# A change to a kernel

A Trainium2 kernel in Tile. Each change is traced through the code before it is run; then its result is given, and at the end why.

## The inputs

From the reference program:

~~~python
D_MODEL = 2048
BATCH = 1
SEQ = 256
DEPTH = 1
HEAD_DIM = 64
Q_BLOCK = 128
RMS_EPS = 1e-6
MASK_VALUE = -1e30
ALIBI_MAX_EXP = 8.0
FOX_HEADS = 7
NSA_HEADS = 8
NSA_KV_GROUPS = 2
NSA_CMP_LEN = 32
NSA_CMP_STRIDE = 16
NSA_SEL_BLOCK = 64
NSA_TOP_N = 16
NSA_WINDOW = 512
NSA_FORCE_SCORE = 1e4
DIL_CONFIGS = ((128, 1), (512, 4), (2048, 16))
DIL_HEADS_PER_GROUP = 3
DIL_HEADS = DIL_HEADS_PER_GROUP * len(DIL_CONFIGS)
DIFF_HEADS = 4
DIFF_QK_DIM = 64
DIFF_V_DIM = 2 * DIFF_QK_DIM
MIX_WIDTH = (FOX_HEADS + NSA_HEADS + DIL_HEADS) * HEAD_DIM + DIFF_HEADS * DIFF_V_DIM
D_FF = ((8 * D_MODEL + 3 * 256 - 1) // (3 * 256)) * 256
NSA_KV = NSA_KV_GROUPS * HEAD_DIM
N_IN = sum(w for _, w in IN_SPLITS)
CHUNK = 64
N_MEM = 256
NORM_EPS = 1e-6
NEG_INF = -1e30
A_HEADS = 8
A_HEAD_DIM = 128
A_WIDTH = A_HEADS * A_HEAD_DIM
A_LEFT_CHUNKS = 8
A_BAND = (A_LEFT_CHUNKS + 1) * CHUNK
REL_CLIP = 128
B_HEADS = 16
B_HEAD_DIM = 64
B_WIDTH = B_HEADS * B_HEAD_DIM
DECAY_LORA = 64
def setup_inputs(seed=0):
    out = dict(first_inputs(seed))
    for name, value in second_inputs(seed + 1).items():
        if name != "x":
            out[name + "_2"] = value
    return out
def setup_inputs(seed=0):
    import zlib
    import numpy as np
    out = dict(_drawn_inputs(seed))
    spreads = {}
    factors = {'norm_mix_g': 8.0,
     'norm_ffn_g': 7.757,
     'fox_f_bias': 3.138,
     'nsa_cmp_pos': 6.67,
     'diff_lambda': 3.861,
     'diff_subln_g': 8.0,
     'a_q_g_2': 8.0,
     'a_k_g_2': 8.0,
     'b_mu_w_2': 64.0,
     'b_k_k_2': 64.0,
     'b_k_a_2': 11.862,
     'b_ln_b_2': 22.434,
     'mem_norm_g_2': 8.0,
     'c_q_g_2': 8.0,
     'c_k_g_2': 8.0,
     'a_rel_bias_2': 8.0,
     'b_w2_2': 5.679,
     'b_ln_w_2': 4.788}
    for name, (base, spread) in spreads.items():
        noise = np.random.default_rng([zlib.crc32(name.encode()), seed]).standard_normal(out[name].shape)
        drawn = base * np.exp(spread * noise) if base else spread * noise
        out[name] = jnp.asarray(drawn.astype(out[name].dtype))
    for name, factor in factors.items():
        out[name] = (out[name] * factor).astype(out[name].dtype)
    return out
~~~

## The kernel

This version passes the check below. Parts that the changes do not touch are left out, as marked.

~~~python
import heapq
from collections import deque
from contextlib import ExitStack
import numpy as np
import concourse.bass as bass
import concourse.tile as tile
from concourse import mybir
from concourse._compat import with_exitstack
F32 = mybir.dt.float32
F32R = mybir.dt.float32r
AF = mybir.ActivationFunctionType
OP = mybir.AluOpType
AX = mybir.AxisListType
PSUM = bass.MemoryType.PSUM
D = 2048
S = 256
NT = D // 128
N_IN = 5919
D_FF = 5632
N2 = 16512
NEG = -1e30
EM05 = float(np.exp(-0.5))
FOX_Q, FOX_K, FOX_V = 0, 448, 896
NSA_Q, CMP_K, CMP_V, SLC_K, SLC_V, WIN_K, WIN_V = 1351, 1863, 1991, 2119, 2247, 2375, 2503
DIL_Q, DIL_K, DIL_V = 2655, 3231, 3807
DIF_Q, DIF_K, DIF_V = 4383, 4895, 5407
def shape_constants():
# ... lines 28 to 31 left out
    def table(slope, ok):
        return np.where(ok, -np.float32(slope) * dist, np.float32(NEG)).astype(np.float32)
    def slopes(n):
        return (2.0 ** (-8.0 * np.arange(1, n + 1) / n)).astype(np.float32)
    tabs = [table(0.0, causal)]
    tabs += [table(s, causal) for s in slopes(8)]
    for h, s in enumerate(slopes(9)):
        win, dil = ((128, 1), (512, 4), (2048, 16))[h // 3]
        tabs.append(table(s, causal & (dist % dil == 0) & (dist <= win)))
    tabs += [table(s, causal) for s in slopes(4)]
    tabs = np.stack(tabs)
# ... lines 43 to 45 left out
    cons["ident"] = np.eye(128)
    cons["ones"] = np.ones((128, 128))
    cons["bones"] = (c64[:, None] == c64[None, :])
    cons["anti"] = np.eye(128)[::-1]
    same = c64[:, None] == c64[None, :]
# ... lines 51 to 56 left out
    for b in (16, 32):
        lm.append((s64[:, None] // (2 * b) == t64[None, :] // (2 * b))
                  & (s64[:, None] // b % 2 == 0) & (t64[None, :] // b % 2 == 1))
    cons["lmask"] = np.concatenate(lm, 1)
    cons["qeye"] = np.tile(np.eye(16).reshape(1, 256), (128, 1))
# ... lines 62 to 65 left out
    cons["vmask"] = (i[:, None] // 16 == np.arange(8)[None, :])
    ctab = np.full((128, 2, 8, 16), NEG)
    cm = np.zeros((128, 2, 16))
    for qt in range(2):
        tq = qt * 128 + np.arange(128)
        dc = (tq[:, None] - (np.arange(15) * 16 + 31)[None, :]).astype(np.float32)
        for h, s in enumerate(slopes(8)):
            ctab[:, qt, h, :15] = np.where(dc >= 0, -s * dc, NEG)
        cm[:, qt, :15] = dc >= 0
    cons["ctab"] = ctab.reshape(128, 256)
    cons["cmask"] = cm.reshape(128, 32)
    out, off = [], {}
    for phase in PHASES:
        cols, parts = 0, []
        for k in phase:
            v = np.asarray(cons[k], np.float32)
            off[k] = (cols, v.shape[1])
            cols += v.shape[1]
            parts.append(v)
        out.append(np.ascontiguousarray(np.concatenate(parts, 1), np.float32))
    return tabs, out, off
PHASES = (("ident", "ones", "bones", "anti"),
          ("trif", "vmask", "ctab", "cmask"),
          ("sel7",),
          ("tri", "gmask", "lmask"),
          ("qeye",))
TABS, CONST, COFF = shape_constants()
BUFS = {"q": 12, "dt": 6, "e": 8, "pt": 4, "tab": 3, "b2": 3, "tq": 1}
SLOTS = 52
WB = {"W": 3, "Wh": 3, "Wl": 3}
AT = {"fox": 8, "nsa": 10, "dil": 8, "diff": 4, "pre": 4, "solve": 20, "a": 5, "c": 2}
ADA_START = ((0, 4), (1, 5), (2, 6), (3, 7))
ADA_FIRST = 4
XS_AT = 2
EARLY = [[(FOX_Q, 128), (FOX_Q + 128, 128)], [(FOX_K, 128), (FOX_K + 128, 128)],
         [(FOX_Q + 256, 128), (FOX_K + 256, 128)],
         [(FOX_Q + 384, 64), (DIL_Q + 512, 64), (FOX_K + 384, 64), (DIL_K + 512, 64)],
         [(CMP_K, 128), (CMP_V, 128)],
         [(NSA_Q, 64), (NSA_Q + 256, 64), (NSA_Q + 64, 64), (NSA_Q + 320, 64)],
         [(NSA_Q + 128, 64), (NSA_Q + 384, 64), (NSA_Q + 192, 64), (NSA_Q + 448, 64)],
         [(SLC_K, 128), (WIN_K, 128)],
         [(DIL_Q, 128), (DIL_Q + 128, 128)], [(DIL_K, 128), (DIL_K + 128, 128)],
         [(DIL_Q + 256, 128), (DIL_Q + 384, 128)], [(DIL_K + 256, 128), (DIL_K + 384, 128)]]
AHEAD = (0, 4, 2, 0)
ADA_RATE = 1.4
RATES = (0.5, 0.8, 0.8, 0.8, 1.0)
SUMMED = (14, 14)
NARROW = {"start"}
HEADS = (0, 1, 2, 3, 4, 5, 7, 11, 8, 12, 9, 13, 10, 14, 15, 18, 16, 19, 17, 20, 21, 22, 6, 23)
ROWS = {"w_out": np.concatenate([np.arange(64 * h, 64 * h + 64) for h in HEADS] + [np.arange(1536, 2048)])}
class Tiles:
    def __init__(self, n, make):
        self.n, self.make, self.made = n, make, {}
    def __len__(self):
        return self.n
    def __getitem__(self, k):
        if k not in self.made:
            self.made[k] = self.make(k)
        return self.made[k]
class Build:
    def __init__(self, ctx, tc, I, out):
        self.tc, self.nc, self.I, self.out = tc, tc.nc, I, out
        P = lambda name, bufs, **k: ctx.enter_context(tc.tile_pool(name=name, bufs=bufs, **k))
# ... lines 129 to 133 left out
        self.pd = P("pdense", 4, space=PSUM)
        self.pp = P("pside", 4, space=PSUM)
        self.dp = P("dram", 1, space=bass.MemoryType.DRAM)
        self.todo, self.seq = [], 0
        self.bg, self.credit, self.rate, self.chunks = deque(), 0.0, 0.0, 0
        self.C = {}
        self.packed = {w: [[], 0] for w in WEIGHTS}
        self.at = 0
        self.active = []
        self.parts = {}
        self.sq = {}
        self.turn = 0
    def slot(self, shape=(128, 512), dt=F32):
        return self.sp.tile(list(shape), dt, name="s", tag="s")
    def tmp(self, shape=(128, 256), tag="q"):
        return self.tp.tile(list(shape), F32, name=tag, tag=tag, bufs=BUFS[tag])
    def pin(self, ins):
        self.tc.keep_in_program_order(ins)
    def tiny(self, n, p=128):
        t = self.yp.tile([128, 32], F32, name="y", tag="y")
        return t[:p, :n]
    def ps(self, name="ps"):
        return self.pp.tile([128, 512], F32, name="ps", tag="p")
    def mm(self, out, lhsT, rhs, start=True, stop=True):
        self.nc.tensor.matmul(out, lhsT, rhs, start=start, stop=stop)
    def tr(self, out, in_, p0=0):
        n = in_.shape[0]
        self.nc.tensor.transpose(out, in_, self.ident[p0:p0 + n, p0:p0 + n])
    def load(self, dst, src):
        self.pin(self.nc.sync.dma_start(dst, src))
    def rsqrt(self, out, x, t):
        v = self.nc.vector
        self.nc.scalar.activation(out, x, AF.Abs_reciprocal_sqrt)
        v.scalar_tensor_tensor(t, out, -0.5, out, op0=OP.mult, op1=OP.mult)
        v.tensor_tensor(t, t, x, op=OP.mult)
        v.scalar_tensor_tensor(out, t, 1.5, out, op0=OP.add, op1=OP.mult)
    def split(self, out, src):
        self.nc.scalar.copy(out[:, :256], src)
        self.nc.vector.tensor_tensor(out[:, 256:], src, out[:, :256], op=OP.subtract)
    def split_scaled(self, src, g):
        x = self.slot(dt=F32R)
        self.nc.scalar.activation(x[:, :256], src, AF.Copy, scale=g)
        self.nc.vector.scalar_tensor_tensor(x[:, 256:], src, g, x[:, :256], op0=OP.mult, op1=OP.subtract)
        return x
    def total(self, ps):
        if self.narrow:
            return ps[:, :256]
        t = self.tmp(tag="dt")
        self.nc.scalar.copy(t, ps[:, 256:512])
        self.nc.vector.tensor_tensor(t, ps[:, :256], t, op=OP.add)
        return t
    def comb(self, ps, out, scale=1.0):
        nc = self.nc
        if self.narrow:
            nc.scalar.activation(out, ps[:, :256], AF.Copy, scale=scale)
        elif scale == 1.0:
            t = self.tmp(tag="dt")
            nc.scalar.copy(t, ps[:, 256:512])
            nc.vector.tensor_tensor(out, ps[:, :256], t, op=OP.add)
        else:
            t = self.tmp(tag="dt")
            nc.scalar.activation(t, ps[:, 256:512], AF.Copy, scale=scale)
            nc.vector.scalar_tensor_tensor(out, ps[:, :256], scale, t, op0=OP.mult, op1=OP.add)
    def later(self, n, fn):
        self.seq += 1
        heapq.heappush(self.todo, (self.at + n, self.seq, fn))
    def begin(self, fn):
        self.active.append(fn())
        self.advance(self.active[-1])
    def advance(self, task):
        if next(task, self) is self:
            self.active.remove(task)
    def step(self):
        self.at += 1
        for task in list(self.active):
            self.advance(task)
        while self.todo and self.todo[0][0] <= self.at:
            self.begin(heapq.heappop(self.todo)[2])
    def drain(self):
        while self.todo or self.active:
            self.step()
    def wait(self, ready):
        while not ready():
            yield
    def trickle(self, rate):
        self.credit += rate
        while self.credit >= 1 and self.bg:
            self.credit -= 1
            self.bg.popleft()()
        if not self.bg:
            self.credit = 0
    def settle(self, n):
        while self.chunks < n:
            self.bg.popleft()()
    def piece(self, w, row0, segs, k0, nk, ncols):
        nc = self.nc
        W = self.wp.tile([128, 1024], F32, name="W", bufs=WB["W"])
        Wh = self.wp.tile([128, 1024], F32R, name="Wh", bufs=WB["Wh"])
        Wl = self.wp.tile([128, 1024], F32R, name="Wl", bufs=WB["Wl"])
        nc.sync.dma_start(W[:, :nk * ncols], self.pack(w, row0 + k0 * 128, nk, segs))
        n = nk * ncols
        nc.scalar.copy(Wh[:, :n], W[:, :n])
        nc.vector.tensor_tensor(Wl[:, :n], W[:, :n], Wh[:, :n], op=OP.subtract)
        r = lambda t: t[:, :n].rearrange("p (k c) -> p k c", k=nk)
        return r(Wh), r(Wl)
    def whole(self, w, row0, segs, k0, nk, ncols):
        name = ("W", "Wh", "Wl")[self.turn % 3]
        self.turn += 1
        W = self.wp.tile([128, 1024], F32, name=name, bufs=WB[name])
        self.nc.sync.dma_start(W[:, :nk * ncols], self.pack(w, row0 + k0 * 128, nk, segs))
        return W[:, :nk * ncols].rearrange("p (k c) -> p k c", k=nk)
    def unit_b(self, X, w, segs, evacs, row0=0, full=False):
        nb = len(evacs)
        K = len(X)
        first, part = self.parts.pop((w, tuple(segs)), (0, None))
        if part is not None:
            evacs = [self.add_part(part[:, b * 256:b * 256 + 256], evacs[b]) for b in range(nb)]
        ps = [self.pd.tile([128, 512], F32, name="pd", tag="pd") for _ in range(nb)]
        kp = 1024 // (128 * nb)
        for k0 in range(first, K, kp):
            nk = min(kp, K - k0)
            if full:
                W = self.whole(w, row0, segs, k0, nk, 128 * nb)
            else:
                Wh, Wl = self.piece(w, row0, segs, k0, nk, 128 * nb)
            tiles = [(b, k0 + j, slice(b * 128, b * 128 + 128), j) for b in range(nb) for j in range(nk)]
            for b, k, c, j in tiles:
                if full:
                    self.mm(ps[b][:, :256], W[:, j, c], X[k], k == 0, k == K - 1)
                elif self.narrow:
                    self.mm(ps[b][:, :256], Wh[:, j, c], X[k][:, :256], k == first, False)
                    self.mm(ps[b][:, :256], Wh[:, j, c], X[k][:, 256:], False, False)
                else:
                    self.mm(ps[b], Wh[:, j, c], X[k], k == first, False)
            for b, k, c, j in () if full else tiles:
                self.mm(ps[b][:, :256], Wl[:, j, c], X[k][:, :256], False, k == K - 1)
            if k0 + nk == K:
                for b in range(nb):
                    evacs[b](ps[b])
            self.trickle(self.rate)
            self.step()
    def ahead(self, X, w, segs):
        part = self.slot()
        copy = lambda b: lambda ps: self.nc.scalar.copy(part[:, b * 256:b * 256 + 256], ps[:, :256])
        self.unit_b(X, w, segs, [copy(0), copy(1)])
        self.parts[w, tuple(segs)] = len(X), part
    def add_part(self, part, evac):
        def f(ps):
            self.nc.vector.tensor_tensor(ps[:, :256], ps[:, :256], part, op=OP.add)
            evac(ps)
        return f
    def unit_a(self, X, w, segs, n, evac, full=False):
        K = len(X)
        ps = [self.pd.tile([128, 512], F32, name="pd", tag="pd") for _ in range(2)]
        kp = 1024 // n
        for k0 in range(0, K, kp):
            nk = min(kp, K - k0)
            if full:
                W = self.whole(w, 0, segs, k0, nk, n)
# ... lines 293 to 308 left out
    def pack(self, w, row0, nk, segs, flip=False):
        cols = sum(n for _, n in segs)
        off = self.packed[w][1]
        self.packed[w][0].append((row0, nk, tuple(segs), flip))
        self.packed[w][1] += 128 * nk * cols
        return self.I[w][off:off + 128 * nk * cols].rearrange("(p c) -> p c", p=128)
    def setup(self):
        nc, I = self.nc, self.I
        con = self.cp.tile([128, CONST[0].shape[1]], F32, name="con")
        nc.sync.dma_start(con, I["const0"])
        self.C.update({k: con[:, o:o + n] for k, (o, n) in COFF.items() if k in PHASES[0]})
        self.ident = self.C["ident"]
        self.ones = self.C["ones"]
    def consts(self, n):
        w = CONST[n].shape[1]
        for a in range(0, w, 512):
            t = self.slot()
            b = min(a + 512, w)
            self.load(t[:, :b - a], self.I[f"const{n}"][:, a:b])
            for k in PHASES[n]:
                o, c = COFF[k]
                if a <= o < b:
                    self.C[k] = t[:, o - a:o - a + c]
    def ada_setup(self):
# ... lines 333 to 335 left out
        nc.scalar.activation(t, c, AF.Tanh, scale=0.5)
        nc.vector.scalar_tensor_tensor(t, t, 1.0, c, op0=OP.add, op1=OP.mult)
        self.cact = self.cp.tile([128, 16], F32, name="cact")
        nc.vector.tensor_scalar(self.cact, t, 0.5, None, op0=OP.mult)
        self.mod = self.cp.tile([128, 96], F32, name="mod")
        crow = self.tmp((128, 2, 1024), tag="tq")
        self.crow = [crow[:, a] for a in range(2)]
        for a in range(4):
# ... lines 344 to 347 left out
            p = self.ps()
            self.mm(p, self.ones, d)
            nc.scalar.copy(self.crow[a // 2][:, a % 2 * 512:a % 2 * 512 + 512], p)
    def ada_queue(self, chunks):
        for group in chunks:
            st = {n: {} for n in group}
            for k in range(8):
                for n in group:
                    self.bg.append(lambda n=n, k=k, st=st: self.ada_piece(n, k, st[n]))
    def ada_done(self, n, p):
        self.nc.vector.tensor_tensor(self.mod[:, 4 * n:4 * n + 4], p, self.adab[:, 4 * n:4 * n + 4], op=OP.add)
        self.chunks += 1
    def ada_piece(self, n, k, st):
# ... lines 361 to 364 left out
        W = self.tmp((128, 1024), tag="b2")
        self.load(W, self.pack("ada_w", half * 1024, 8, [(f * 128, 128)], True))
        nc.vector.scalar_tensor_tensor(W, W, 1.0, self.crow[half], op0=OP.mult, op1=OP.mult, accum_out=acc[:, k:k + 1])
        if k == 7:
            a = acc.rearrange("p (f x) -> p f x", x=2)
# ... lines 370 to 372 left out
    def load_feat(self, src):
        ts = []
        for j in range(8):
            t = self.slot()
            self.load(t, src[j])
            ts.append(t)
        return ts
    def feat_rstd(self, ts):
        nc, v = self.nc, self.nc.vector
        acc = None
# ... lines 383 to 397 left out
    def column(self, r, name):
        p = self.ps()
        o = self.cp.tile([128, 2], F32, name=name)
        for t in range(2):
            self.mm(p[:, t:t + 1], r[0:1, t * 128:t * 128 + 128], self.ones[0:1, 0:1])
        self.nc.vector.tensor_copy(o, p[:, :2])
        return o
    def start(self):
        self.narrow = "start" in NARROW
        nc, I = self.nc, self.I
        self.setup()
        w = PARW
        cols = self.cp.tile([128, w], F32, name="cols")
# ... lines 411 to 413 left out
        self.V = o = {}
        at = 192
# ... lines 416 to 424 left out
        def scaled(k):
            x = half(pairs, k)
            nc.scalar.activation(x, half(mem, k), AF.Copy, scale=par[:, 80 + k:81 + k])
            return x
        X = Tiles(NT, scaled)
# ... lines 430 to 432 left out
        v.tensor_scalar(o["aqg"], o["aqg"], 128.0 ** -0.5, None, op0=OP.mult)
        v.tensor_scalar(o["cqg"], o["cqg"], 1.0 / 16.0, None, op0=OP.mult)
        v.tensor_scalar(o["subln"], o["subln"], 1.0 - 0.2, None, op0=OP.mult)
        self.ka1 = self.cp.tile([128, 8], F32, name="ka1")
        v.tensor_scalar(self.ka1, o["ka"], -1.0, 1.0, op0=OP.mult, op1=OP.add)
        self.mk_d = self.dp.tile([8, 128, 256], F32, name="mk_d")
        self.mv_d = self.dp.tile([2, 128, 1024], F32, name="mv_d")
# ... lines 440 to 463 left out
        def mv_evac(n):
            def f(t, ps):
                y = self.slot()
                nc.scalar.activation(y, ps, AF.Copy, scale=rm[:, t:t + 1])
                nc.gpsimd.dma_start(self.mv_d[t][:, n * 512:(n + 1) * 512], y)
            return f
# ... lines 470 to 479 left out
        A = self.tiny(16)
# ... lines 481 to 497 left out
    def scores(self, heads):
        nc, v = self.nc, self.nc.vector
        ps = [self.ps() for _ in heads]
        for lo, hi, q0 in ((0, 256, 128), (256, 384, 0)):
# ... lines 502 to 508 left out
        for p, (_, _, tab, _) in zip(ps, heads):
# ... lines 510 to 521 left out
        return out
    def weigh(self, e, f):
        for a, (lo, hi) in enumerate(((0, 256), (256, 384))):
            self.nc.scalar.activation(e[:, lo:hi], e[:, lo:hi], AF.Copy, scale=f[:, a:a + 1])
    def pt(self, e):
        p = self.ps()
        self.tr(p[:, 0:128], e[:, 256:384])
        self.tr(p[:, 128:256], e[:, 0:128])
        self.tr(p[:, 256:384], e[:, 128:256])
        t = self.tmp((128, 384), tag="pt")
        self.nc.scalar.copy(t, p[:, :384])
        return t
    def pv(self, heads, start=True, stop=True):
        for o, v0, v1, t in heads:
            self.mm(o, v0, t[:, 0:256], start, False)
        for o, v0, v1, t in heads:
            self.mm(o[:, 128:256], v1, t[:, 256:384], False, stop)
    def halves(self, p, heads):
        return [p[64 * a:64 * a + 64, :256] for a in range(len(heads))]
    def table(self, n):
        t = self.tmp((128, 256), tag="tab")
        self.load(t, self.I["tabs"][n])
        return t
    def put(self, t, ps, rows=slice(0, 128)):
        if self.O[t] is None:
            self.O[t] = self.slot(dt=F32R)
        o = self.O[t][rows]
        self.nc.scalar.copy(o[:, :256], ps[rows, :256])
        self.nc.vector.tensor_tensor(o[:, 256:], ps[rows, :256], o[:, :256], op=OP.subtract)
    def recip(self, s):
        r = self.tiny(s.shape[1])
        self.nc.vector.reciprocal(r, s)
        return r
    def fox_heads(self, hs):
        tab = self.table(0)
        yield from self.wait(lambda: self.ncum is not None)
        es = []
        for e, m, sm in self.scores([(self.hq[h], self.hk[h], tab, (self.sel7[h], self.ncum[h % 2])) for h in hs]):
# ... lines 560 to 562 left out
        ts = [self.pt(e) for e in es]
# ... lines 564 to 566 left out
        self.pv([(o, fv(0, h), fv(1, h), t) for o, h, t in zip(self.halves(p, hs), hs, ts)])
# ... lines 568 to 609 left out
    def nsa_gates(self):
        nc = self.nc
        g = self.cp.tile([128, 48], F32, name="gates")
        for t in range(2):
            nc.scalar.activation(g[:, 24 * t:24 * t + 24], self.nv[t][:, 256:280], AF.Tanh, scale=0.5)
        nc.vector.tensor_scalar(g, g, 0.5, 0.5, op0=OP.mult, op1=OP.add)
        self.gate = g.rearrange("p (t h b) -> p t h b", t=2, b=3)
    def nsa_compress(self):
        nc, v, I = self.nc, self.nc.vector, self.I
# ... lines 619 to 622 left out
        for kv in range(2):
            w1 = self.tmp((128, 1024), tag="b2") if kv else self.wp.tile([128, 1024], F32, name="W", bufs=WB["W"])
# ... lines 625 to 652 left out
        nc.scalar.activation(y, y, AF.Tanh, scale=float(np.sqrt(2.0 / np.pi)))
# ... lines 654 to 691 left out
        sm = self.tiny(16)
        v.tensor_reduce(sm, e3, axis=AX.X, op=OP.add)
# ... lines 694 to 707 left out
    def nsa_heads(self, j):
# ... lines 709 to 712 left out
        es = []
# ... lines 714 to 723 left out
        ts = [[self.pt(e) for e in pair] for pair in es]
        yield from self.wait(lambda: self.pct is not None)
        yield
        p = self.ps()
# ... lines 728 to 734 left out
    def dil_triples(self, run, pairs):
        nc, v = self.nc, self.nc.vector
        M = {i: self.tiny(6) for i in run}
        Z = {i: self.tiny(6) for i in run}
        es = {}
# ... lines 740 to 777 left out
    def diff_lam(self):
# ... lines 779 to 788 left out
        self.nlam = self.cp.tile([128, 1], F32, name="nlam")
# ... lines 790 to 793 left out
        tab = self.table(18 + h)
        es, fs = [], []
        yield
        rows = (slice(0, 64), slice(64, 128))
        for e, _, sm in self.scores([(self.fq[h][s], self.fk[h][s], tab, None) for s in rows]):
# ... lines 799 to 802 left out
        for a, (lo, hi) in enumerate(((0, 256), (256, 384))):
# ... lines 804 to 824 left out
    def mixer(self):
        self.narrow = "mixer" in NARROW
        I, X = self.I, self.X
# ... lines 828 to 835 left out
        slots = {}
        def dest(kind, scale):
            s = slots.get(kind)
            if s is None or s[1] == 2:
                s = slots[kind] = [self.slot(), 0]
            d = s[0][:, s[1] * 256:s[1] * 256 + 256]
            s[1] += 1
            return d, (lambda ps: self.comb(ps, d, scale))
        def block(segs, kind, scale=1.0):
            d, ev = dest(kind, scale)
            return d, ev, segs
        def pair(b0, b1):
            self.unit_b(X, w, b0[2] + b1[2], [b0[1], b1[1]])
            return b0[0], b1[0]
# ... lines 850 to 860 left out
        def keep(dst, n):
            def f(t, ps):
                dst[t] = self.slot()
                self.nc.scalar.copy(dst[t][:, :n], ps)
            return f
# ... lines 866 to 920 left out
    def residual(self, f, g, ss=None, gain=None):
        nc = self.nc
        def ev(ps):
            h = self.h[f]
            nc.vector.scalar_tensor_tensor(h, self.total(ps), g[:, f:f + 1], h, op0=OP.mult, op1=OP.add)
            if ss is None:
                return
            self.square_sum(ss, 0, f, h, 1.0)
            if gain is not None:
                self.square_sum(ss, 1, f, h, gain[:, f:f + 1])
                self.X.append(self.split_scaled(h, self.gg[:, f:f + 1]))
        return ev
    def square_sum(self, ss, i, f, h, scale):
        nc, sq = self.nc, self.sq
# ... lines 935 to 951 left out
    def turned(self, src, dst, k, scale=None):
# ... lines 953 to 968 left out
    def ffn(self):
        self.narrow = "ffn" in NARROW
        nc, I = self.nc, self.I
# ... lines 972 to 975 left out
        A = self.tiny(16)
        nc.vector.scalar_tensor_tensor(A, self.mod[:, 64:80], 1.0, self.par[:, 32:48], op0=OP.add, op1=OP.mult)
        X = []
# ... lines 979 to 987 left out
        for hh in range(2):
            G = []
# ... lines 990 to 994 left out
                def gate(b):
                    def f(ps):
                        nc.scalar.activation(gs[b], self.total(ps), AF.Silu)
                    return f
                def up(b):
                    def f(ps):
                        t = self.tmp()
                        nc.vector.tensor_tensor(t, self.total(ps), gs[b], op=OP.mult)
                        x = self.slot(dt=F32R)
                        self.split(x, t)
                        G.append(x)
                    return f
# ... lines 1007 to 1019 left out
    def final_norm(self):
# ... lines 1021 to 1035 left out
        self.xd = self.dp.tile([8, 128, 512], F32, name="xd")
        def x2_part(j):
            t = self.tmp((128, 1024), tag="b2")[:, :512]
            for a in range(2):
                k = 2 * j + a
                v.scalar_tensor_tensor(t[:, a * 256:a * 256 + 256], self.h[k], par[:, 48 + k:49 + k], r1,
                                       op0=OP.mult, op1=OP.mult)
            nc.gpsimd.dma_start(self.xd[j], t)
            yield
        for j in range(8):
            self.later(2 + 2 * j, lambda j=j: x2_part(j))
    def comb_r(self, ps, out, scale=1.0):
        x = self.total(ps)
        if scale == 1.0:
            self.nc.vector.tensor_tensor(out, x, self.rt, op=OP.mult)
        else:
            self.nc.vector.scalar_tensor_tensor(out, x, scale, self.rt, op0=OP.mult, op1=OP.mult)
    def silu_half(self, z):
        t = self.tmp()
        self.nc.scalar.activation(t, z, AF.Tanh)
        self.nc.vector.scalar_tensor_tensor(z, t, 1.0, z, op0=OP.add, op1=OP.mult)
    def rw_lora(self):
        nc, v, I = self.nc, self.nc.vector, self.I
        w = "w_in_2"
        wa = self.slot()
        def ev(ps):
            self.pin(v.memset(wa[:, 0:1], 0.0))
            self.comb_r(ps, wa[:, 1:257])
# ... lines 1064 to 1091 left out
    def rw_lerp(self, raw, i, which):
        v = self.nc.vector
        d = self.tmp()
        v.tensor_tensor(d, raw[:, 0:256], raw[:, 1:257], op=OP.subtract)
        o = self.tmp() if which < 2 else self.rw[i]["vb"][:, :256]
        v.scalar_tensor_tensor(o, d, self.V["mu"][:, which * 8 + i:which * 8 + i + 1], raw[:, 1:257],
                               op0=OP.mult, op1=OP.add)
        return o
    def rw_pre(self, i, raw):
        nc, v = self.nc, self.nc.vector
        V = self.V
# ... lines 1103 to 1117 left out
        nc.scalar.activation(Pi, p, AF.Exp, scale=-1.0)
# ... lines 1119 to 1123 left out
        nc.scalar.activation(a, p, AF.Tanh, scale=0.5, bias=V["a0"][:, i:i + 1])
        v.tensor_scalar(a, a, 0.5, 0.5, op0=OP.mult, op1=OP.add)
        q = self.tmp()
        nc.scalar.activation(q, k, AF.Square, scale=V["kk"][:, i:i + 1])
# ... lines 1128 to 1155 left out
        for c in range(4):
            for h in range(2):
                s = slice(64 * h, 64 * h + 64)
                self.mm(pg[h][:, c * 128:c * 128 + 128], bk[s, c].rearrange("p x t -> p (x t)"),
                        ar[s, c].rearrange("p x t -> p (x t)"))
        for h in range(2):
            s = slice(64 * h, 64 * h + 64)
            v.tensor_tensor(gm[h], pg[h].rearrange("p (c t) -> p c t", c=4),
                            self.C["gmask"][:, None, :].to_broadcast([128, 4, 128]), op=OP.mult)
# ... lines 1165 to 1167 left out
        for c in range(4):
            self.tr(p[:, c * 128:c * 128 + 128], bk[:, c].rearrange("p x t -> p (x t)"))
        st["bkt"] = self.slot((128, 4, 128))
        nc.scalar.copy(st["bkt"], p.rearrange("p (c t) -> p c t", c=4))
    def rw_solve(self, g):
        nc, v = self.nc, self.nc.vector
        B = self.tmp((128, 16, 16))
# ... lines 1175 to 1179 left out
        Q = self.tmp((128, 16, 16))
# ... lines 1181 to 1186 left out
        T = self.tmp((128, 16, 16))
# ... lines 1188 to 1192 left out
        for h in range(2):
            for b in range(4):
                s = slice(h * 64 + b * 16, h * 64 + b * 16 + 16)
                for x in range(2):
                    dst = tq[s, :, :, x, b * 16:b * 16 + 16].rearrange("p j c t -> p (j c) t")
# ... lines 1198 to 1200 left out
    def rw_merge(self, i):
# ... lines 1202 to 1205 left out
        ro = [half(), half()]
        hs = (slice(0, 64), slice(64, 128))
        for h, s in enumerate(hs):
            for m in range(2):
                v.tensor_tensor(ro[m][s], st["gm"][h][s, :, 0:64],
# ... lines 1211 to 1234 left out
    def rw_scan(self, g, c):
        nc, v = self.nc, self.nc.vector
        R = [self.rw[4 * g + j] for j in range(4)]
        hs = [slice(0, 64), slice(64, 128)]
        if c == 0:
            self.rwo = [self.slot((128, 2, 256)) for _ in range(2)]
            for j in range(4):
                R[j]["o"] = self.rwo[j // 2][:, j % 2, :]
        ST, O = self.rwst, self.rwo
        cs = slice(c * 64, c * 64 + 64)
        half = lambda: self.tmp((128, 384), tag="e")[:, :256].rearrange("p (c t) -> p c t", c=4)
        uv = [half(), half()]
# ... lines 1247 to 1307 left out
    def rw_post(self, i):
# ... lines 1309 to 1314 left out
        q = self.tmp()
        nc.scalar.activation(q, o, AF.Square)
        yield
        p = self.ps()[:, :256]
# ... lines 1319 to 1321 left out
        r = self.tmp()
        self.rsqrt(r, x, q)
        v.tensor_tensor(o, o, r, op=OP.mult)
        nc.scalar.activation(o, o, AF.Identity, scale=self.V["lnw"][:, i:i + 1], bias=self.V["lnb"][:, i:i + 1])
        v.tensor_tensor(o, o, st["bv"], op=OP.add)
        st["y"] = o
    def rwkv(self):
        nc, I = self.nc, self.I
        w = "w_in_2"
        self.rw = {}
        self.rd = self.dp.tile([2, 2, 4, 4, 64, 64], F32, name="rd")
        self.qd = self.dp.tile([2, 2, 128, 16, 16], F32, name="qd")
# ... lines 1334 to 1337 left out
        def raw_evac(i, which):
            def f(ps):
                s = self.tmp((128, 257), tag="e")
                self.pin(nc.vector.memset(s[:, 0:1], 0.0))
                self.comb_r(ps, s[:, 1:257])
                raws[i, which] = s
            return f
        def group(g):
            for i in range(4 * g, 4 * g + 4, 2):
                for which in range(3):
                    self.unit_b(self.X, w, [(4096 + which * 1024 + i * 128, 256)],
                                [raw_evac(i, which), raw_evac(i + 1, which)])
                for a in range(2):
                    self.later(AT["pre"] * a, lambda i=i + a: self.rw_pre(i, [raws.pop((i, j)) for j in range(3)]))
            self.later(AT["pre"] * 2, lambda: chain(g))
        def chain(g):
            four = range(4 * g, 4 * g + 4)
            yield from self.wait(lambda: all("bkt" in self.rw.get(i, ()) for i in four))
            self.rw_solve(g)
            for _ in range(AT["solve"]):
                yield
            run = []
            for i in four:
                run.append(self.rw_merge(i))
                yield from together(run, 2)
            yield from together(run, 1)
            for c in range(4):
                yield from self.rw_scan(g, c)
            run = []
            for i in four:
                run.append(self.rw_post(i))
                yield from together(run, 2)
            yield from together(run, 1)
        def together(run, n):
            while len(run) >= n:
                for r in list(run):
                    if next(r, self) is self:
                        run.remove(r)
                yield
        self.rw_group = group
        def z_evac(i):
            def f(ps):
                z = self.tmp()
                self.comb_r(ps, z, 0.5)
                self.silu_half(z)
                st = self.rw[i]
                nc.vector.tensor_tensor(z, z, st["y"], op=OP.mult)
                self.yb[i] = self.slot(dt=F32R)
                self.split(self.yb[i], z)
            return f
        self.bz = lambda i: self.unit_b(self.X, w, [(7168 + i * 128, 256)],
                                        [z_evac(i), z_evac(i + 1)])
    def a_bias(self):
        nc, v = self.nc, self.nc.vector
        rb = self.slot()
        self.load(rb[:8, :257], self.I["a_rel_bias_2"][0])
        p = self.ps()
        for a in range(2):
            self.tr(p[:, 8 * a:8 * a + 8], rb[:8, 128 * a:128 * a + 128])
        t = self.tiny(16)
        v.tensor_copy(t, p[:, :16])
# ... lines 1399 to 1402 left out
        v.tensor_copy(f[:8, 0:128], rb[:8, 256:257].to_broadcast([8, 128]))
        v.tensor_copy(f[:8, 128:384], p[:8, 0:256])
        self.fd = self.dp.tile([128, 8, 383], F32, name="fd")
        row = self.dp.tile([8, 383], F32, name="row")
        nc.gpsimd.dma_start(row, f[:8, :383])
        nc.gpsimd.dma_start(self.fd, row[None].to_broadcast([128, 8, 383]))
    def qk_norm(self, groups, gains, width):
        nc, v = self.nc, self.nc.vector
        qs = []
        for ys in groups:
            for y in ys:
                q = self.tmp()
                nc.scalar.activation(q, y, AF.Square)
                qs.append(q)
        yield
        for ys, gs in zip(groups, gains):
            p = self.ps()[:, :256]
            for a, y in enumerate(ys):
                q = qs.pop(0)
                self.mm(p, self.ones, q, a == 0, a == len(ys) - 1)
            x = self.tmp()
            v.tensor_scalar(x, p, 1.0 / width, 1e-6, op0=OP.mult, op1=OP.add)
            r = self.tmp()
            self.rsqrt(r, x, q)
            for y, g in zip(ys, gs):
                v.scalar_tensor_tensor(y, y, g, r, op0=OP.mult, op1=OP.mult)
        yield
    def a_head(self, h, q, k):
        nc, v = self.nc, self.nc.vector
        yield from self.qk_norm([[q], [k]], [[self.V["aqg"]], [self.V["akg"]]], 128)
        tr = self.tmp(tag="tab")
        self.load(tr, bass.AP(tensor=self.fd.tensor, offset=self.fd.offset + h * 383 + 127,
                              ap=[[8 * 383 - 1, 128], [1, 256]]))
        v.memset(tr[0:64, 192:256], NEG)
        p = self.ps()
        self.mm(p[:, 0:256], q[:, 128:256], k)
        self.mm(p[:, 256:384], q[:, 0:128], k[:, 0:128])
        e = self.tmp((128, 384), tag="e")
        m = self.tiny(2)
        sm = self.tiny(2)
        for a, (lo, hi, t0) in enumerate(((0, 256, 0), (256, 384, 128))):
            v.tensor_tensor_reduce(e[:, lo:hi], p[:, lo:hi], tr[:, t0:256], scale=1.0, scalar=-3e38,
                                   op0=OP.add, op1=OP.max, accum_out=m[:, a:a + 1])
        v.tensor_scalar(m, m, -1.0, None, op0=OP.mult)
        for a, (lo, hi) in enumerate(((0, 256), (256, 384))):
            nc.scalar.activation(e[:, lo:hi], e[:, lo:hi], AF.Exp, bias=m[:, a:a + 1], accum_out=sm[:, a:a + 1])
        self.weigh(e, self.recip(sm))
        yield
        t = self.pt(e)
        yield
        p = self.ps()[:, :256]
        c = slice(128 * (h % 4), 128 * (h % 4) + 128)
        self.pv([(p, self.av[h // 4][0][:, c], self.av[h // 4][1][:, c], t)])
        nc.vector.tensor_copy(q, p)
        self.yao[h] = q
    def c_head(self, h, q):
        nc, v = self.nc, self.nc.vector
        yield from self.qk_norm([q], [[self.V["cqg"][:, a:a + 1] for a in range(2)]], 256)
        mk = self.slot((128, 2, 256))
        self.load(mk, self.mk_d[2 * h:2 * h + 2].rearrange("a p m -> p a m"))
        mv = self.slot((128, 2, 256))
        self.load(mv, self.mv_d[:, :, 256 * h:256 * h + 256].rearrange("t p c -> p t c"))
        p = self.ps()
        e = self.slot((128, 2, 256))
        m = self.tiny(2)
        sm = self.tiny(2)
        for t in range(2):
            for a in range(2):
                self.mm(p[:, t * 256:t * 256 + 256], q[a][:, t * 128:t * 128 + 128], mk[:, a, :], a == 0, a == 1)
        v.tensor_reduce(m, p.rearrange("p (t c) -> p t c", t=2), axis=AX.X, op=OP.max)
        v.tensor_scalar(m, m, -1.0, None, op0=OP.mult)
        for t in range(2):
            nc.scalar.activation(e[:, t], p[:, t * 256:t * 256 + 256], AF.Exp, bias=m[:, t:t + 1],
                                 accum_out=sm[:, t:t + 1])
        r = self.recip(sm)
        for t in range(2):
            v.tensor_scalar(e[:, t], e[:, t], r[:, t:t + 1], None, op0=OP.mult)
        yield
        p = self.ps().rearrange("p (m q) -> p m q", m=2)
        for mt in range(2):
            for t in range(2):
                self.tr(p[:, mt, t * 128:t * 128 + 128], e[:, t, mt * 128:mt * 128 + 128])
        pt = self.slot((128, 2, 256))
        nc.scalar.copy(pt, p)
        yield
        p = self.ps().rearrange("p (a q) -> p a q", a=2)
        for a in range(2):
            for mt in range(2):
                self.mm(p[:, a], mv[:, mt, a * 128:a * 128 + 128], pt[:, mt], mt == 0, mt == 1)
        for a in range(2):
            v.tensor_copy(q[a], p[:, a])
            self.yco[2 * h + a] = q[a]
    def second(self):
        self.narrow = "second" in NARROW
        nc, v, I = self.nc, self.nc.vector, self.I
        w = "w_in_2"
        self.final_norm()
        self.consts(3)
        self.consts(4)
        self.rwkv()
        self.rw_group(0)
        self.a_bias()
        self.av = [[None, None], [None, None]]
        def av_evac(n):
            def f(t, ps):
                self.av[n][t] = self.slot()
                v.tensor_scalar(self.av[n][t], ps, self.rcol[:, t:t + 1], None, op0=OP.mult)
            return f
        for n in range(2):
            self.unit_a(self.X, w, [(2048 + n * 512, 512)], 512, av_evac(n))
        self.yao = [None] * 8
        for h in range(0, 8, 2):
            s = [self.slot(), self.slot()]
            ev = lambda x: [lambda ps, a=a: self.comb_r(ps, s[x][:, a * 256:a * 256 + 256]) for a in range(2)]
            self.unit_b(self.X, w, [(h * 128, 256)], ev(0))
            self.unit_b(self.X, w, [(1024 + h * 128, 256)], ev(1))
            for a in range(2):
                c = slice(a * 256, a * 256 + 256)
                self.later(AT["a"] * a, lambda h=h + a, s=s, c=c: self.a_head(h, s[0][:, c], s[1][:, c]))
        self.rw_group(1)
        self.yco = [None] * 8
        for h in range(4):
            s = self.slot()
            ev = [lambda ps, a=a, s=s: self.comb_r(ps, s[:, a * 256:a * 256 + 256]) for a in range(2)]
            self.unit_b(self.X, w, [(8320 + h * 256, 256)], ev)
            self.later(AT["c"], lambda h=h, s=s: self.c_head(h, [s[:, :256], s[:, 256:]]))
        self.ya, self.yc = [None] * 8, [None] * 8
        def z_evac(src, dst, i):
            def f(ps):
                z = self.tmp()
                self.comb_r(ps, z, 0.5)
                self.silu_half(z)
                v.tensor_tensor(z, z, src[i], op=OP.mult)
                dst[i] = self.slot(dt=F32R)
                self.split(dst[i], z)
            return f
        for base, src, dst in ((3072, self.yao, self.ya), (9344, self.yco, self.yc), (0, 0, 0)):
            if not base:
                self.drain()
            for i in range(0, 8, 2):
                if not base:
                    self.bz(i)
                    continue
                self.unit_b(self.X, w, [(base + i * 128, 256)],
                            [z_evac(src, dst, i), z_evac(src, dst, i + 1)])
        self.narrow = "gates" in NARROW
# ... lines 1549 to 1552 left out
        M = [None] * 16
        for n in range(4):
            m = sums[:, n % 2]
            for x, (base, y, wu) in enumerate(ups):
                gs = self.tmp((128, 1024), tag="b2")
                def gate(t, ps, gs=gs):
                    nc.scalar.activation(gs[:, t * 512:t * 512 + 512], ps, AF.Tanh, scale=half[:, t:t + 1])
                def up(t, ps, gs=gs, m=m, x=x):
                    a = slice(t * 512, t * 512 + 512)
                    d = gs[:, a] if x else m[:, a]
                    v.scalar_tensor_tensor(d, gs[:, a], 1.0, ps, op0=OP.add, op1=OP.mult)
                    if x:
                        v.tensor_tensor(m[:, a], m[:, a], d, op=OP.add)
                self.unit_a(self.X, w, [(base + n * 512, 512)], 512, gate)
                self.unit_a(y, wu, [(n * 512, 512)], 512, up)
            self.later(1, lambda m=m, n=n: self.turned(m, M, 4 * n, 0.5))
        def out_evac(k):
            def f(ps):
                x = xs[k // 2][:, k % 2 * 256:k % 2 * 256 + 256]
                v.tensor_tensor(x, self.total(ps), x, op=OP.add)
                nc.sync.dma_start(self.out[k * 128:k * 128 + 128], x)
            return f
# ... lines 1575 to 1578 left out
def tile_hybrid_two_blocks(ctx, tc, ins, out):
    b = Build(ctx, tc, ins, out)
    b.start()
    b.mixer()
    b.ffn()
    b.second()
    return b.packed
WEIGHTS = ("ada_w", "w_in", "w_out", "ffn_w_gate", "ffn_w_up", "ffn_w_down", "w_mem_kv_2", "w_in_2",
           "w_up_a_2", "w_up_b_2", "w_up_c_2", "w_o_2")
PARAMS = (("mu", 24), ("a0", 8), ("kk", 8), ("ka", 8), ("rk", 8), ("lnw", 8), ("lnb", 8), ("aqg", 1), ("akg", 1),
          ("cqg", 2), ("ckg", 2), ("subln", 1), ("pos", 32), ("muwa", 1))
SMALL = ("fox_f_bias", "nsa_cmp_w1", "nsa_cmp_w2", "diff_lambda", "b_w2_2", "b_w0_2", "b_a2_2", "a_rel_bias_2")
PARW = 192 + sum(n for _, n in PARAMS)
COLUMNS = ("c", "norm_mix_g", "norm_ffn_g", "final_norm_g", "norm_g_2", "mem_norm_g_2", "ada_b",
           "b_mu_rkv_2", "b_a0_2", "b_k_k_2", "b_k_a_2", "b_r_k_2", "b_ln_w_2", "b_ln_b_2", "a_q_g_2", "a_k_g_2",
           "c_q_g_2", "c_k_g_2", "diff_subln_g", "nsa_cmp_pos", ("b_mu_w_2", "b_mu_a_2"))
def lay_columns(inputs):
    out = []
    for k in COLUMNS:
        v = np.concatenate([inputs[n].reshape(-1) for n in k]) if isinstance(k, tuple) else inputs[k].reshape(-1)
        out.append(v.reshape(-1, 128).T)
    return np.concatenate(out, 1)
def lay_features(x):
    return x[0].T.reshape(8, 2, 128, 256).transpose(0, 2, 1, 3).reshape(8, 128, 512)
def lay_blocks(w, specs, rows=None):
    w = w.reshape(-1, w.shape[-1])
    if rows is not None:
        w = w[rows]
    out = []
    for row0, nk, segs, flip in specs:
        b = np.concatenate([w[row0:row0 + nk * 128, c:c + n] for c, n in segs], 1)
        out.append((b.T if flip else b.reshape(nk, 128, -1).transpose(1, 0, 2)).reshape(-1))
    return np.concatenate(out)
def kernel(**inputs):
    import concourse.bacc as _bacc
    import concourse.tile as _tile
    from concourse import mybir as _mybir
    from concourse.bass_utils import run_bass_kernel_spmd as _run
    nc = _bacc.Bacc("TRN2", target_bir_lowering=False, num_devices=1)
    inputs = {k: np.asarray(v) for k, v in inputs.items()}
    laid = {"cols": lay_columns(inputs), "xt": lay_features(inputs["x"]), "memt": lay_features(inputs["mem_2"]),
            "tabs": TABS}
    laid.update({f"const{n}": c for n, c in enumerate(CONST)})
    laid.update({k: inputs[k] for k in SMALL})
    shapes = {k: v.shape for k, v in laid.items()}
    shapes.update({k: (inputs[k].size,) for k in WEIGHTS})
    shapes["w_in"] = (D * (N_IN + 1),)
    aps = {k: nc.dram_tensor(f"in_{k}_dram", s, _mybir.dt.float32, kind="ExternalInput").ap()
           for k, s in shapes.items()}
    out = nc.dram_tensor("out_0_dram", (2048, 256), _mybir.dt.float32, kind="ExternalOutput").ap()
# ... lines 1629 to 1636 left out
~~~

## The check

Each version is built for the chip and then run in the instruction-level simulator with its race detector on. The run must end, and the outputs must be finite and agree with the reference within bounds. A version can fail by a data race, a semaphore race, a deadlock, NaN or inf, wrong values, a read of memory that it has not written, or a refusal by the build. The simulator fills memory that was never written with NaN and refuses most reads of bytes that still belong to an earlier tile. Tile gives a tile its slot at its first write; tiles of one tag take their slots in the order in which the code first writes them, while other ready work may be reordered; a deadlock over slots is found when the kernel is built.

## Change 1, to the kernel above

~~~diff
--- before.py
+++ after.py
@@ -93,7 +93,7 @@
 BUFS = {"q": 12, "dt": 6, "e": 8, "pt": 4, "tab": 3, "b2": 3, "tq": 1}
 SLOTS = 52
 WB = {"W": 3, "Wh": 3, "Wl": 3}
-AT = {"fox": 8, "nsa": 10, "dil": 8, "diff": 4, "pre": 4, "solve": 20, "a": 5, "c": 2}
+AT = {"fox": 8, "nsa": 10, "dil": 8, "diff": 4, "pre": 4, "solve": 20, "c": 2}
 ADA_START = ((0, 4), (1, 5), (2, 6), (3, 7))
 ADA_FIRST = 4
 XS_AT = 2
@@ -1427,34 +1427,46 @@
             for y, g in zip(ys, gs):
                 v.scalar_tensor_tensor(y, y, g, r, op0=OP.mult, op1=OP.mult)
         yield
-    def a_head(self, h, q, k):
+    def a_pair(self, h, qs, ks):
         nc, v = self.nc, self.nc.vector
-        yield from self.qk_norm([[q], [k]], [[self.V["aqg"]], [self.V["akg"]]], 128)
-        tr = self.tmp(tag="tab")
-        self.load(tr, bass.AP(tensor=self.fd.tensor, offset=self.fd.offset + h * 383 + 127,
-                              ap=[[8 * 383 - 1, 128], [1, 256]]))
-        v.memset(tr[0:64, 192:256], NEG)
+        halves = [slice(256 * a, 256 * a + 256) for a in range(2)]
+        q, k = [qs[:, c] for c in halves], [ks[:, c] for c in halves]
+        gq, gk = [self.V["aqg"]], [self.V["akg"]]
+        yield from self.qk_norm([[q[0]], [k[0]], [q[1]], [k[1]]], [gq, gk, gq, gk], 128)
+        yield
+        es = []
+        for a in range(2):
+            tr = self.tmp(tag="tab")
+            self.load(tr, bass.AP(tensor=self.fd.tensor, offset=self.fd.offset + (h + a) * 383 + 127,
+                                  ap=[[8 * 383 - 1, 128], [1, 256]]))
+            v.memset(tr[0:64, 192:256], NEG)
+            p = self.ps()
+            self.mm(p[:, 0:256], q[a][:, 128:256], k[a])
+            self.mm(p[:, 256:384], q[a][:, 0:128], k[a][:, 0:128])
+            e = self.tmp((128, 384), tag="e")
+            m = self.tiny(2)
+            sm = self.tiny(2)
+            for b, (lo, hi, t0) in enumerate(((0, 256, 0), (256, 384, 128))):
+                v.tensor_tensor_reduce(e[:, lo:hi], p[:, lo:hi], tr[:, t0:256], scale=1.0, scalar=-3e38,
+                                       op0=OP.add, op1=OP.max, accum_out=m[:, b:b + 1])
+            v.tensor_scalar(m, m, -1.0, None, op0=OP.mult)
+            for b, (lo, hi) in enumerate(((0, 256), (256, 384))):
+                nc.scalar.activation(e[:, lo:hi], e[:, lo:hi], AF.Exp, bias=m[:, b:b + 1],
+                                     accum_out=sm[:, b:b + 1])
+            self.weigh(e, self.recip(sm))
+            es.append(e)
+        yield
+        yield
+        ts = [self.pt(e) for e in es]
+        yield
         p = self.ps()
-        self.mm(p[:, 0:256], q[:, 128:256], k)
-        self.mm(p[:, 256:384], q[:, 0:128], k[:, 0:128])
-        e = self.tmp((128, 384), tag="e")
-        m = self.tiny(2)
-        sm = self.tiny(2)
-        for a, (lo, hi, t0) in enumerate(((0, 256, 0), (256, 384, 128))):
-            v.tensor_tensor_reduce(e[:, lo:hi], p[:, lo:hi], tr[:, t0:256], scale=1.0, scalar=-3e38,
-                                   op0=OP.add, op1=OP.max, accum_out=m[:, a:a + 1])
-        v.tensor_scalar(m, m, -1.0, None, op0=OP.mult)
-        for a, (lo, hi) in enumerate(((0, 256), (256, 384))):
-            nc.scalar.activation(e[:, lo:hi], e[:, lo:hi], AF.Exp, bias=m[:, a:a + 1], accum_out=sm[:, a:a + 1])
-        self.weigh(e, self.recip(sm))
-        yield
-        t = self.pt(e)
-        yield
-        p = self.ps()[:, :256]
-        c = slice(128 * (h % 4), 128 * (h % 4) + 128)
-        self.pv([(p, self.av[h // 4][0][:, c], self.av[h // 4][1][:, c], t)])
-        nc.vector.tensor_copy(q, p)
-        self.yao[h] = q
+        for a in range(2):
+            c = slice(128 * ((h + a) % 4), 128 * ((h + a) % 4) + 128)
+            av = self.av[h // 4]
+            self.pv([(p[:, halves[a]], av[0][:, c], av[1][:, c], ts[a])])
+        v.tensor_copy(qs, p)
+        for a in range(2):
+            self.yao[h + a] = q[a]
     def c_head(self, h, q):
         nc, v = self.nc, self.nc.vector
         yield from self.qk_norm([q], [[self.V["cqg"][:, a:a + 1] for a in range(2)]], 256)
@@ -1516,9 +1528,7 @@
             ev = lambda x: [lambda ps, a=a: self.comb_r(ps, s[x][:, a * 256:a * 256 + 256]) for a in range(2)]
             self.unit_b(self.X, w, [(h * 128, 256)], ev(0))
             self.unit_b(self.X, w, [(1024 + h * 128, 256)], ev(1))
-            for a in range(2):
-                c = slice(a * 256, a * 256 + 256)
-                self.later(AT["a"] * a, lambda h=h + a, s=s, c=c: self.a_head(h, s[0][:, c], s[1][:, c]))
+            self.later(1, lambda h=h, s=s: self.a_pair(h, s[0], s[1]))
         self.rw_group(1)
         self.yco = [None] * 8
         for h in range(4):
~~~

### Trace

1. The hunks in order.
 - `AT` loses the key `"a"`. No buffer is touched.
 - `a_head(h, q, k)` becomes `a_pair(h, qs, ks)`. It covers heads h and h+1, with four squares (tag "q"), two "tab", two "e" and two "pt" tiles, `tiny` tiles, "p" banks, and one bank shared by both outputs.
 - `second` queues one `a_pair` per h with delay 1, where it had queued two `a_head` tasks 0 and 5 steps later.

2. The removed key. The only printed use of `AT["a"]` was in the replaced loop; the others are `AT["pre"]`, `AT["solve"]` and `AT["c"]`. Lines of the mixer and others are left out; nothing printed outside the old loop names that key. `a_head` had one caller in print, also replaced.

3. Arguments. `s = [self.slot(), self.slot()]` is made per h, and `ev(0)`, `ev(1)` write columns 0:256 and 256:512 of each through `comb_r`. The queued lambda binds `h=h, s=s` by default argument, so the next trip cannot replace them. `qs` is `s[0]`, written by `unit_b` on weight column h*128 (two heads of 128); `ks` is `s[1]`, from 1024 + h*128. Both evacuations are emitted before `later`. q[0] and k[0] are head h, q[1] and k[1] are head h+1, as in the old slice `c`.

4. Normalisation. Does `qk_norm` pair squares with the right tensors? It appends squares of q0, k0, q1, k1, then pops them in that order, one per group, since each group holds one tensor. Each matmul has `a == 0` and `a == len(ys) - 1`, thus start and stop together, into a fresh bank. The gains list is `[gq, gk, gq, gk]`, and each zip yields one pair. Width 128 suits one head of 128 rows. In-place scaling of each 256-column half touches only that half.

5. Can tag "q" (12 buffers) fill? Suppose `unit_b` for h ends at step T. With nb = 2, `kp = 4`, and 16 feature tiles give four pieces, so four steps per call.
 - T+1: four squares are emitted and held.
 - T+2: four rounds follow, each adding x and r. Round one holds 4+2 = 6; its q, x and r are finished after the final multiply. Rounds two to four hold 5, 4 and 3.
 - The own peak is therefore 6, against 4 before.

 Who else holds "q" then? In `rw_post` one square crosses a yield, for at most two runs. `rw_solve` is called without a yield. The `rw_pre` tasks of group 0 start at most four steps after their last unit, while the two `unit_a` calls and two `unit_b` calls precede the first pair. Group 1's first `rw_pre` begins after three `unit_b` calls, that is T+13 for h = 6, past T+2. The held tiles inside `rw_merge`, `rw_scan` and `rw_pre` are left out, so their exact count cannot be formed; the printed ones leave room.

6. Tag "e" (8 buffers). For h = 6, with group 1 following:
 - T+1 squares; T+2 rounds, ending on the yield inside `qk_norm`; T+3 the extra yield; T+4 both scores, so two "e" tiles; T+5 idle; T+6 `pt` for both; T+7 output.
 - `raw_evac` takes two "e" tiles in each unit, before steps T+4, T+8 and T+12. At T+4 the sum is 2 raws + 2 = 4. At T+8 the pair's tiles are already read, giving 4, then 6.
 - The old second head began at T+5, scored at T+7 and transposed at T+8, so its tile stood beside four raws, a sum of 5.

 At the border with the raws, pressure falls. replaced Six of eight is already reached by raws alone at another moment, beside chain 0 if it still runs. No cycle follows from the printed lines.

7. Tags "tab", "pt", "y". Two `tr` tiles are used in one advance with three buffers; the first is last read by its own `tensor_tensor_reduce` before later work needs it. "pt" has four buffers and `ts` holds two over one yield; the pair ends at T+7 and the next begins at T+9, so pairs do not stack. `c_head` takes slots for its transposes. The `m`, `sm` and reciprocal tiles end within the same advance through `weigh`.

8. The bias load. Offset is (h+a)*383+127 with row step 8*383-1 = 3063. The last element for head 7, partition 127 is 7*383 + 127 + 127*3063 + 255 = 2681 + 127 + 389001 + 255 = 392064. `fd` holds 128*8*383 = 392192 elements, so it is inside. The `fd` store is emitted in `a_bias`, before the loop, and the handle is the same tensor. The memset on `tr[0:64, 192:256]` follows the load per tile.

9. Index renaming in the scores. The inner loop now uses `b`, so `a` stays the head number. `m[:, b:b+1]` and `sm[:, b:b+1]` fill both columns. `t0` is 0 and 128, giving 256 and 128 bias columns, matching 0:256 and 256:384 of `p`. Reads of `q[a]` and `k[a]` are both after normalisation.

10. The shared output bank. `p` is [128, 512] F32, 2 KiB, one bank. The PE order is:
 - a=0: start into 0:256, then accumulate into 128:256.
 - a=1: start into 256:512, then accumulate into 384:512.

 Does the second start spoil head h? The Trainium skill's PSUM page says a start clears the written bits of the whole bank in the quadrants written, not the data. It would harm a group still open. Group 0's accumulate is emitted before that start, and matmuls complete in program order once issued. Could the scheduler swap them? Group 0's accumulate is emitted before the second start into the same bank of the same tile, and two TensorE instructions there get queue order; it needs `ts[0]`, already needed by its start, plus `av[1]`, written many steps earlier, and has the earlier priority. `c_head` emits the same two-group form in one bank, though that alone proves nothing; the queue order of TensorE instructions in one bank of a tile is what settles it. After the second start, bits of 384:512 are set by its own 256-wide write, so the accumulate adds.

11. Evacuation. `v.tensor_copy(qs, p)` reads one PSUM operand and writes 512 fp32 columns of SBUF, legal for VectorE. It overwrites both q halves after their score matmuls, in tracked tiles. It reads the bank after all four matmuls. `self.yao[h + a] = q[a]` then views the correct half: h in 0:256, h+1 in 256:512.

12. V columns. `c` is 128*((h+a)%4). For h = 6, a = 1 it is 384:512, and h//4 = 1. As h is even, `self.av[h // 4]` serves both heads. `av_evac` wrote those tiles before the loop, and `yao` is read only in `z_evac`, after group 1 and the four c units, well past T+7.

13. Weighing. Every index, operand and bank closes. The riskiest new access is the second start into the shared bank, closed by head h's accumulate being emitted before it. The residual doubt is slot pressure on "q" and "e" beside left-out parts of the scan and merge. The forecast is a pass.

Verdict before the run: it passes the check (chance of passing: 88 in 100).

### Result

The version passed the check. It also gave the right result on a Trainium2 chip.

## Why change 1 passed

A near version deadlocked:

~~~text
DeadlockException: Deadlock detected!
Tile s_14706 (needed by I-14707, InstActivation from kernel.py::166) is waiting for a slot of tag 's' (without tag= or offset=, a tile's tag is its name) of pool 'slots' (bufs=52); all of that tag's slots are held by s_11951, s_11960, s_12097, s_12108, s_12245, s_12256, s_12393, s_12404, s_12541, s_12552, s_12689, s_12700, s_12837, s_12852, s_12991, s_13004, s_13009, s_13029, s_13031, s_13090, s_13115, s_13120, s_13125, s_13481, s_13568, s_13616, s_13617, s_13632, s_13673, s_13724, s_13760, s_13761, s_13815, s_13956, s_14031, s_14063, s_14064, s_14079, s_14114, s_14161, s_14193, s_14194, s_142 [cut]
[cut]
~~~

From that version to this one:

~~~diff
--- before.py
+++ after.py
@@ -1430,21 +1430,9 @@
     def a_pair(self, h, qs, ks):
         nc, v = self.nc, self.nc.vector
-        sq = []
-        for y in (qs, ks):
-            sq.append(self.slot())
-            nc.scalar.activation(sq[-1], y, AF.Square)
-        yield
-        for y, q2, g in zip((qs, ks), sq, (self.V["aqg"], self.V["akg"])):
-            p = self.ps()
-            self.mm(p, self.ones, q2)
-            x = self.slot()
-            v.tensor_scalar(x, p, 1.0 / 128, 1e-6, op0=OP.mult, op1=OP.add)
-            r = self.slot()
-            self.rsqrt(r, x, q2)
-            v.scalar_tensor_tensor(y, y, g, r, op0=OP.mult, op1=OP.mult)
-        yield
-        yield
         halves = [slice(256 * a, 256 * a + 256) for a in range(2)]
         q, k = [qs[:, c] for c in halves], [ks[:, c] for c in halves]
+        gq, gk = [self.V["aqg"]], [self.V["akg"]]
+        yield from self.qk_norm([[q[0]], [k[0]], [q[1]], [k[1]]], [gq, gk, gq, gk], 128)
+        yield
         es = []
         for a in range(2):
~~~

The place most exposed is slot supply. `SLOTS = 52` serves residents such as `self.X` and every pair's `qs` and `ks`. `a_pair` adds no slot of its own: `yield from self.qk_norm(...)` takes squares, `x` and `r` from `self.tmp()`, tag "q" with 12 buffers, where round one holds 4 + 2 = 6 of this pair's tiles.

The near version took these from `self.slot()`: two squares, then `x` and `r`, four extra slots in its first round. The message says `s_14706`, "needed by I-14707, InstActivation from kernel.py::166", waits with all 52 slots held. Counted from the printed listing and its left-out marks, that line is `nc.scalar.activation(out, x, AF.Abs_reciprocal_sqrt)` in `rsqrt`. Of the printed callers only the near `a_pair` passes a slot as `out`, so the tile is very likely its `r`. The holder list is cut; which release lay behind the wait is likely later work, not shown.

The rule comes from the message and the task's statement: a tile waits at its first write for a slot of its tag, and a cycle of such waits fails the build. The near version never reached a chip.

The shared output bank also holds. Head h's group finishes before head h+1's start, which, by the Trainium skill's PSUM page, clears bits and not data. This version gave right results on the chip.

The trace in hindsight. The forecast was right. The reasons were incomplete: no step counts tag 's', the tag that ran out in the near version. Step 5 came nearest, by placing the squares, `x` and `r` in "q" and recounting 6, 5, 4, 3 against 12; that placement is what keeps slots free. The timing T+1 to T+7, the `fd` bound 392064 under 392192 and the next pair at T+9 all recount.

Steps 5 and 6 rest partly on left-out lines of `rw_merge`, `rw_scan` and `rw_pre`; the pass settles their doubt about "q" and "e". Step 10's "has the earlier priority" is not what holds the order; the queue order of TensorE instructions in one bank of a tile is, and the right result in the simulator and on the chip agrees with it.

To carry over. When per-head work is merged into wider tiles, check which pool tag each temporary draws from, and count the tiles long-lived under that tag before counting the temporaries' own peak.
